# A change to a kernel

A Trainium2 kernel in raw Bass. Each change is traced through the code before it is run; then its result is given, and at the end why.

## The inputs

From the reference program:

~~~python
D_MODEL = 1024
BATCH = 1
SEQ = 512
DEPTH = 1
D_MIX = D_MODEL
HEAD_DIM = 64
N_Q_HEADS = 8
N_KV_HEADS = 2
Q_PER_KV = N_Q_HEADS // N_KV_HEADS
D_ATTN = N_Q_HEADS * HEAD_DIM
D_CONV = D_MIX - D_ATTN
CONV_WIDTH = 31
WINDOW = 128
BLOCK = 128
N_BUCKETS = 32
MAX_EXACT = N_BUCKETS // 2
MAX_DISTANCE = 128
D_FF = int(math.ceil(8 * D_MODEL / 3 / 256) * 256)
EPS = 1e-6
D_Q = N_Q_HEADS * HEAD_DIM
D_KV = N_KV_HEADS * HEAD_DIM
D_IN = D_Q + 2 * D_KV + 2 * D_CONV
A_GROUPS = 4
A_GROUP_DIM = 128
A_WIDTH = A_GROUPS * A_GROUP_DIM
CHUNK = 128
N_HEADS = 4
HEAD_DIM_2 = 128
B_WIDTH = N_HEADS * HEAD_DIM_2
KV_LATENT = 256
ROT_DIM = HEAD_DIM_2 // 4
IDX_HEADS = 4
IDX_DIM = 64
IDX_ROT = IDX_DIM // 4
TOPK_MAX = 256
Q_BLOCK = 128
ROPE_THETA = 500000.0
N_BRANCHES = 2
PEER_HEADS = 8
PEER_KEY_DIM = 256
PEER_HALF = PEER_KEY_DIM // 2
N_KEYS = 128
N_EXPERTS = N_KEYS * N_KEYS
PEER_TOPK = 16
PEER_BLOCK = 128
IN_WIDTH = sum(SPLITS)
_drawn_inputs = setup_inputs
def setup_inputs(seed=0):
    out = dict(first_inputs(seed))
    for name, value in second_inputs(seed + 1).items():
        if name != "x":
            out[name + "_2"] = value
    return out
def setup_inputs(seed=0):
    import zlib
    import numpy as np
    out = dict(_drawn_inputs(seed))
    spreads = {}
    factors = {'conv_ln_b': 3.159,
     'attn_sinks': 7.174,
     'norm1_g_2': 5.615,
     'v_norm_g_2': 25.198,
     'v_norm_b_2': 24.584,
     'spatial_b_2': 2.785,
     'kv_norm_g_2': 8.0,
     'q_norm_g_2': 8.0,
     'k_norm_g_2': 8.0,
     'norm2_g_2': 56.396}
    for name, (base, spread) in spreads.items():
        noise = np.random.default_rng([zlib.crc32(name.encode()), seed]).standard_normal(out[name].shape)
        drawn = base * np.exp(spread * noise) if base else spread * noise
        out[name] = __import__('jax').numpy.asarray(drawn.astype(out[name].dtype))
    for name, factor in factors.items():
        out[name] = (out[name] * factor).astype(out[name].dtype)
    return out
~~~

## The kernel

This version passes the check below. Parts that the changes do not touch are left out, as marked.

~~~python
import math
from contextlib import ExitStack
import numpy as np
import concourse.bass as bass
from concourse import mybir
F32 = mybir.dt.float32
F32R = mybir.dt.float32r
I32 = mybir.dt.int32
U32 = mybir.dt.uint32
ALU = mybir.AluOpType
ACT = mybir.ActivationFunctionType
AX_X = mybir.AxisListType.X
P = 128
T = 512
NT = T // P
D = 1024
KD = D // P
EPS = 1e-6
NEG = -1e30
TAKEN = -3e38
HD = 64
# ... lines 22 to 25 left out
CC = 4
# ... lines 27 to 29 left out
GR = 4
TOPK = min(256, T // 4)
# ... lines 32 to 48 left out
NQ = 4
# ... lines 50 to 58 left out
NGATHER = 4
# ... lines 60 to 63 left out
RING = 2
# ... lines 65 to 90 left out
def block_pair_kernel(nc, A, onehot_rows, inv_freq, out):
    ctx = ExitStack()
    with ctx:
        def sb(name, shape, dt=F32, scope=ctx):
            return scope.enter_context(nc.sbuf_tensor(name, shape, dt))
        sems = {}
        def s(name):
            if name not in sems:
                sems[name] = ctx.enter_context(nc.semaphore(name))
            return sems[name]
# ... lines 101 to 104 left out
        def wait_full(eng, key):
            n = number[key]
            eng.wait_ge(s(f"full{n % 8}"), n // 8 + 1)
            return banks[n % 8]
        def wait_read(eng, key):
            n = number[key]
            eng.wait_ge(s(f"free{n % 8}"), n // 8 + 1)
        def frees(key):
            return s(f"free{number[key] % 8}")
        units = []
        unit_at = {}
        def unit(key, k, n, parts):
            unit_at[key] = len(units)
            units.append((k, n, parts))
# ... lines 119 to 121 left out
        QT = NH * HD // P
# ... lines 123 to 125 left out
        for kv in range(2):
            cols = win[QT][:, :, kv * HD:(kv + 1) * HD]
# ... lines 128 to 135 left out
        for c in range(KF):
            unit(("wg", c), KD, P, [(0, A["w_gate"][c])])
            unit(("wu", c), KD, P, [(0, A["w_up"][c])])
        DOWN = [(0, 8), (8, 16), (16, KF)]
# ... lines 140 to 152 stand in the diff
            unit(("wa", c), 4, 2 * P, [(0, A["w_a_out_2"][c])])
            unit(("wb", c), 4, 2 * P, [(0, A["w_b_out_2"][c])])
        for c in range(KD):
# ... lines 156 to 164 left out
        def heads_of(i, per):
            first = (i // 2) * 2 * per + i % 2
# ... lines 167 to 169 left out
        ident = sb("ident", [P, P])
# ... lines 171 to 174 left out
        hT = sb("hT", [P, KD, T])
        XH = sb("XH", [P, KD, T], F32R)
        XL = sb("XL", [P, KD, T], F32R)
# ... lines 178 to 180 left out
        xn = sb("xn", [P, RING, T])
# ... lines 182 to 188 left out
        vec_col, at = {}, 0
# ... lines 190 to 218 left out
        with ExitStack() as sc:
            ug = sb("ug", [P, GR, T], F32, sc)
            gt = sb("gt", [P, 2 * KD, T], F32, sc)
            vga = sb("vga", [P, 4, T], F32, sc)
            vv = sb("vv", [P, NT, P], F32, sc)
            qkT = sb("qkT", [P, 5, T], F32, sc)
            qiT = sb("qiT", [P, 3, T], F32, sc)
            rl = sb("rl", [P, 2, T], F32, sc)
            pT2 = sb("pT2", [P, NT, 4, P], F32, sc)
            wT = sb("wT", [P, GR, P], F32, sc)
            wukv = sb("wukv", [P, 2, 2 * P], F32, sc)
            gkv = sb("gkv", [P, 2 * P], F32, sc)
            gqk = sb("gqk", [P, 2, P], F32, sc)
            causal = sb("causal", [P, P], F32, sc)
# ... lines 233 to 239 stand in the diff
            m8 = sb("m8", [P, 8], F32, sc)
        pflat = pT2[:, :, :, :].rearrange("p a b c -> p (a b c)")
        gvb = pflat[:, 0:1024].rearrange("p (a n) -> p a n", a=2)
        wsr = pflat[:, 1024:1536].rearrange("p (g n) -> p g n", g=GR)
        bsb = pflat[:, 1536:2048].rearrange("p (g n) -> p g n", g=GR)
# ... lines 245 to 257 stand in the diff
        gidx = sb("gidx", [P, HS], U32, late)
        ggate = sb("ggate", [P, HS], F32, late)
        gdot = sb("gdot", [P, HS], F32, late)
# ... lines 261 to 309 left out
        def _(pe):
            taken = [0]
            def take(*key):
                n = taken[0]
                taken[0] += 1
                number[key] = n
                if n >= 8:
                    pe.wait_ge(s(f"free{n % 8}"), n // 8)
                return banks[n % 8]
            def full(last, *key):
                last.then_inc(s(f"full{number[key] % 8}"), 1)
            def split(out, wh, wl, xh, xl, first, last, begins=False):
                mm = pe.matmul(out, wh, xh, start=first, stop=False)
                if begins:
                    mm.then_inc(s("w_begun"), 1)
                pe.matmul(out, wh, xl, start=False, stop=False)
                return pe.matmul(out, wl, xh, start=False, stop=last)
            def unit_views(key):
                u = unit_at[key]
# ... lines 329 to 341 stand in the diff
            def tile(unit_key, key, tokens=T, **kw):
                out = take(*key)
                full(project(unit_key, out[:, 0:tokens], tokens=tokens, **kw), *key)
# ... lines 345 to 364 left out
            def first_projections():
# ... lines 366 to 371 left out
                wh, wl = unit_views(("v", 0))
# ... lines 373 to 449 left out
            def feed_forward():
# ... lines 451 to 453 left out
                for c in range(KD):
                    out = take("y", 1, c)
                    for j, (k0, k1) in enumerate(DOWN):
                        wh, wl = unit_views(("wd", c, j))
# ... lines 458 to 469 left out
            def turn_back(i):
                t, half = i // 2, i % 2
                out = take("hn", i)
# ... lines 473 to 479 stand in the diff
                    for t in range(NT):
# ... lines 481 to 509 stand in the diff
                    for t in (2 * i, 2 * i + 1):
                        for j in range(2):
                            if i == 0:
                                wait_read(pe, ("cT", j))
# ... lines 514 to 525 stand in the diff
                    out = take("z", t)
                    for g in range(GR):
# ... lines 528 to 576 stand in the diff
                        for c in (2 * u, 2 * u + 1):
                            out = take(name, c)
                            full(project((name, u), out[:, :], col=(c % 2) * P, x0=4 * j,
                                         ready=("branch_lo", 4 * j) if c == 0 else None), name, c)
# ... lines 581 to 626 left out
            def down():
                outs = {}
                for x in range(NEXP):
# ... lines 630 to 632 left out
                    for t in range(NTD):
                        tok = slice(t * P, (t + 1) * P)
                        for half in range(2):
                            cols = slice(half * 512, half * 512 + 512)
                            if x == 0:
                                outs[t, half] = take("y2", t, half)
                            mm = split(outs[t, half][:, :], GH[:, x % NGA, tok], GL[:, x % NGA, tok],
                                       WH[:, u % NW, cols], WL[:, u % NW, cols], x == 0, x == NEXP - 1,
                                       begins=t == half == 0)
# ... lines 642 to 647 left out
            attention()
            conv_tail()
# ... lines 650 to 656 stand in the diff
            up_and_gates()
            down()
        def store(eng):
            eng.wait_ge(s("rows_used"), 2 * HS)
            eng.dma_start(out[0, TD:T, :], h_nat[:, NTD, :]).then_inc(s("stored"), 16)
            for t in range(NTD):
                for half in range(2):
                    wait_read(eng, ("y2", t, half))
# ... lines 665 to 667 left out
        def _(sp):
# ... lines 669 to 693 left out
            def second_inputs():
# ... lines 695 to 701 left out
                sp.dma_start(gqk[:, 0, :], A["q_norm_g_2"].partition_broadcast(P)).then_inc(s("gains_landed"), 16)
                sp.dma_start(gqk[:, 1, :], A["k_norm_g_2"].partition_broadcast(P)).then_inc(s("gains_landed"), 16)
                sp.dma_start(gvb[:, 0, :], A["v_norm_g_2"].partition_broadcast(P)).then_inc(s("gains_landed"), 16)
                sp.dma_start(gvb[:, 1, :], A["v_norm_b_2"].partition_broadcast(P)).then_inc(s("gains_landed"), 16)
                sp.dma_start(bsb[:, :, :], A["spatial_b_2"].partition_broadcast(P)).then_inc(s("gains_landed"), 16)
                sp.dma_start(wsr[:, :, :], A["spatial_w_2"][0].rearrange("g t s -> t g s")).then_inc(s("wsr_landed"), 16)
# ... lines 708 to 710 left out
            def load_weighing(x):
                if x >= NAG:
                    sp.wait_ge(s("ga"), x - NAG + 1)
                sp.wait_ge(s(f"a_out{x % NAC}"), 16 * (x // NAC + 1))
                sp.dma_start(ar[:, x % NAG, :], ad[x]).then_inc(s(f"ag_landed{x % NAG}"), 16)
# ... lines 716 to 722 stand in the diff
                wait_read(sp, ("wa", c))
                wait_read(sp, ("wb", c))
            sp.wait_ge(s("merged"), KD)
            sp.dma_start(skn[:, :, :], A["peer_subkeys_2"][0].rearrange("h a n d -> n (h a) d")).then_inc(
                s("subkeys_landed"), 16)
            for u in range(unit_at[("u", 0)], unit_at[("u", NEXP - 1)] + 1):
                stream(u)
                if u == unit_at[("wq", 4)]:
                    sp.wait_ge(s("x_lo"), 4 * KD)
                    sp.dma_start(gain_row, A["norm2_row"].partition_broadcast(P)).then_inc(s("gain_row_landed"), 16)
# ... lines 733 to 749 left out
        def _(pool):
# ... lines 751 to 796 left out
        def _(act):
            cast = [0]
            arrived = [0] * NR
            def cast_to(key_or_u, ahead=1):
                u1 = key_or_u if type(key_or_u) is int else unit_at[key_or_u] + ahead
                while cast[0] <= min(u1, len(units) - 1):
                    u = cast[0]
                    k, n, parts = units[u]
                    arrived[u % NR] += 16 * len(parts)
                    act.wait_ge(s(f"w_landed{u % NR}"), arrived[u % NR])
                    if u >= NW:
                        act.wait_ge(s("w_begun"), u - NW + 2)
                    act.activation(WH[:, u % NW, 0:k * n], wraw[:, u % NR, 0:k * n], ACT.Copy).then_inc(s("w_hi"), 1)
                    cast[0] += 1
# ... lines 811 to 933 left out
            def root(dst, src, n, signal):
                act.activation(dst, src, ACT.Sqrt, bias=eps[:, 0:1], scale=1.0 / n).then_inc(s(signal), 1)
            def second_projections():
                high_of_norm(2)
                for f in range(2):
# ... lines 939 to 948 stand in the diff
                    act.activation(vga[:, t, 0:256], src[:, 0:256], ACT.Square, accum_out=css[:, t:t + 1])
                    act.activation(qi[:, t, 0:4, :], src[:, 256:512].rearrange("p (h d) -> p h d", h=4), ACT.Copy)
                    act.activation(ck[:, t, :], src[:, 0:256], ACT.Copy).then_inc(frees(("ci", t)), 1)
                wait_read(act, ("ci", NT - 1))
# ... lines 953 to 1015 stand in the diff
                            wait_full(act, ("yb", b - 1))
                        act.activation(pT2[:, kt, :, :].rearrange("p h q -> p (h q)"), src[:, :], ACT.Copy).then_inc(
                            frees(("pT2", b, kt)), 1)
# ... lines 1019 to 1024 stand in the diff
                for c in range(4):
                    act.activation(XH[:, c, :], ug[:, c, :], ACT.Copy).then_inc(s("branch_hi"), 1)
                wait_read(act, ("yb", NT - 1))
                for c in range(4):
                    act.activation(XH[:, 4 + c, :], qkT[:, c, :], ACT.Copy).then_inc(s("branch_hi"), 1)
                cast_to(("wb", 3))
                wait_full(act, ("wb", KD - 1))
                for c in range(KD):
                    act.wait_ge(s("merged"), c + 1)
                    act.activation(XH[:, c, :], y[:, c, :], ACT.Copy).then_inc(s("merged_hi"), 1)
# ... lines 1035 to 1124 left out
            def high_weighed(x):
# ... lines 1126 to 1128 left out
                act.activation(GH[:, x % NGA, :], ga[:, x % 2, :], ACT.Copy).then_inc(s("ga_hi"), 1)
# ... lines 1130 to 1137 left out
            attention()
            conv_tail()
            residual(0, 2, lambda c: ("wo", c))
# ... lines 1141 to 1147 stand in the diff
            up_and_gates()
            down()
        @block.vector
        def _(dve):
            links = [0]
            def link(ins):
                links[0] += 1
                ins.then_inc(s("dve_link"), 1)
                dve.wait_ge(s("dve_link"), links[0])
# ... lines 1157 to 1311 left out
            def angles():
# ... lines 1313 to 1319 left out
                for f in range(2):
# ... lines 1321 to 1327 left out
                    link(dve.tensor_scalar(r, r, quarter * 2 * math.pi, PI_BELOW, ALU.add, ALU.min))
                    dve.tensor_scalar(r, r, -PI_BELOW, None, ALU.max).then_inc(s("angles"), 1)
            def rotate(x, half, at, heads, signal=None):
# ... lines 1331 to 1337 stand in the diff
                link(dve.tensor_tensor(tmp[3], x1, sn, ALU.mult))
                dve.tensor_tensor(x1, tmp[0], tmp[1], ALU.subtract)
                last = dve.tensor_tensor(x2, tmp[2], tmp[3], ALU.add)
                last.then_inc(signal, 1) if signal else link(last)
            def second_projections():
                angles()
                dve.wait_ge(s("gains_landed"), 6 * 16)
                dve.wait_ge(s("c_root"), 1)
                link(dve.reciprocal(crs, crs))
# ... lines 1347 to 1368 stand in the diff
                    wait_read(dve, ("kv", i))
                for t in range(NT):
                    sqs = gt[:, 8 + 2 * t:8 + 2 * t + 2, :].rearrange("p a b -> p (a b)")[:, 0:5 * P].rearrange(
                        "p (h d) -> p h d", h=5)
                    link(dve.tensor_tensor(sqs, qk[:, t, :, :], qk[:, t, :, :], ALU.mult))
                    last = dve.tensor_reduce(kss[:, 5 * t:5 * t + 5], sqs, AX_X, ALU.add)
                last.then_inc(s("k_squares"), 1)
                dve.wait_ge(s("k_root"), 1)
                link(dve.reciprocal(krs, krs))
                for t in range(NT):
                    x = qk[:, t, :, :]
# ... lines 1380 to 1385 stand in the diff
                    z = gt[:, 8 + t, :].rearrange("p (g n) -> p g n", g=GR)
                    dve.tensor_tensor(z, src[:, :].rearrange("p (g n) -> p g n", g=GR), bsb[:, :, :], ALU.add).then_inc(
# ... lines 1388 to 1432 stand in the diff
                    dve.wait_ge(s("branch_hi"), c + 1)
                    dve.tensor_tensor(XL[:, c, :], src, XH[:, c, :].bitcast(F32), ALU.subtract).then_inc(
                        s("branch_lo"), 1)
                for c in range(KD):
                    wait_read(dve, ("gt", c))
                    wait_read(dve, ("gt", KD + c))
                    src = wait_full(dve, ("wa", c))
                    dve.tensor_tensor(y[:, c, :], src[:, :], gt[:, c, :], ALU.mult).then_inc(frees(("wa", c)), 1)
                    src = wait_full(dve, ("wb", c))
                    dve.tensor_tensor(gt[:, KD + c, :], src[:, :], gt[:, KD + c, :], ALU.mult).then_inc(
# ... lines 1443 to 1453 left out
            def best16(src, work, values, indices, made, ranked):
                first, rest, second = {}, {}, {}
# ... lines 1456 to 1650 left out
            def down():
# ... lines 1652 to 1658 left out
                for i in range(2 * NTD):
                    src = wait_full(dve, ("y2", i // 2, i % 2))
                    cols = slice(i % 2 * 512, i % 2 * 512 + 512)
                    dve.tensor_tensor(o_sb[:, i // 2, cols], src[:, :], h_nat[:, i // 2, cols], ALU.add).then_inc(
# ... lines 1663 to 1668 left out
            norm(1, 3, "ffn_pre")
            feed_forward()
# ... lines 1671 to 1677 stand in the diff
            gate_matrices()
            down()
def kernel(**inputs):
# ... lines 1681 to 1685 left out
    def tiles(w, n=P):
        k, cols = w.shape[0] // P, w.shape[1] // n
# ... lines 1688 to 1697 left out
    laid["w_in_2_u"] = tiles(w2[:, 0:512])
# ... lines 1699 to 1721 left out
~~~

## The check

Each version is built for the chip and then run in the instruction-level simulator with its race detector on. The run must end, and the outputs must be finite and agree with the reference within bounds. A version can fail by a data race, a semaphore race, a deadlock, NaN or inf, wrong values, a read of memory that it has not written, or a refusal by the build. The simulator fills memory that was never written with NaN and refuses most reads of bytes that still belong to an earlier tile. The race detector takes semaphore waits and drains, with what follows from them, as order. Queue order serves between TensorE's matmuls and transposes, except in the row-tile case below; on another engine it does not order a compute instruction's write after an earlier compute instruction's read, whatever the distance. It also counts as data races, when nothing orders them, two engines on one PSUM bank and 32-partition quadrant, reads included; two matmuls from different row tiles of one tiling mode into one bank and quadrant; and two Pool instructions in which different Q7 cores both read or both write the same 16 partitions, the cores being counted from each operand's start partition. A wait on an engine's compute instruction covers its earlier compute instructions. Most reads of SBUF or PSUM bytes last written under another tensor's name are refused, padding included.

## Change 1, to the kernel above

~~~diff
--- before.py
+++ after.py
@@ -140,13 +140,13 @@
         for c in range(KD):
             for j, (k0, k1) in enumerate(DOWN):
                 unit(("wd", c, j), k1 - k0, P, [(0, A["w_down"][c][:, k0:k1, :])])
-        for c in range(4):
-            unit(("u2", c), KD, P, [(0, A["w_in_2_u"][c])])
         for n, name in ((2, "ci"), (1, "qn"), (0, "vn")):
             for j in range(4):
                 unit((name, j), 2, 512, [(0, A["w_in_2_vqc"][n][:, 2 * j:2 * j + 2, :])])
             if name == "ci":
                 unit(("kw", 0), KD, 68, [(0, A["w_in_2_kw"][0])])
+                for c in range(4):
+                    unit(("u2", c), KD, P, [(0, A["w_in_2_u"][c])])
         for c in range(16):
             unit(("gt", c), KD, P, [(0, A["w_in_2_gates"][c])])
         for c in range(4):
@@ -233,7 +233,8 @@
             ck = sb("ck", [P, NT, 2 * P], F32, sc)
             widx = sb("widx", [P, NT, 4], F32, sc)
             cosin = sb("cosin", [P, 2, NT, NROT], F32, sc)
-            st2 = sb("st2", [P, 96], F32, sc)
+            st2 = sb("st2", [P, 112], F32, sc)
+            isc1 = sb("isc1", [P, 2 * P], F32, sc)
             posi = sb("posi", [P, NT], I32, sc)
             posf = sb("posf", [P, NT], F32, sc)
             invb = sb("invb", [P, NROT], F32, sc)
@@ -245,13 +246,18 @@
         yflat = y[:, :, :].rearrange("p a b -> p (a b)")
         qk = yflat[:, 0:NT * 5 * P].rearrange("p (t h d) -> p t h d", t=NT, h=5)
         qi = yflat[:, NT * 5 * P:NT * 5 * P + NT * 6 * HD].rearrange("p (t h d) -> p t h d", t=NT, h=6)
-        isc, madd = xn[:, 0, :], xn[:, 1, :]
+        xnflat = xn[:, :, :].rearrange("p a n -> p (a n)")
+        isc = [causal[:, :], isc1[:, :], xnflat[:, 0:3 * P], xnflat[:, 3 * P:7 * P]]
+        kwT = rl[0:68, 1, :]
+        vflat = vga[:, :, :].rearrange("p a n -> p (a n)")
+        att = [vflat[:, at:at + 4 * (b + 1) * P].rearrange("p (h n) -> p h n", h=4)
+               for b, at in enumerate((0, 4 * P, 0, 0))]
         cnT = sq
         def rt_angle(f):
             return rt[:, f * P:f * P + NT * NROT]
         css, kss, vsum, vss = st2[:, 0:4], st2[:, 4:24], st2[:, 24:28], st2[:, 28:32]
         crs, krs, vrs, nmean = st2[:, 32:36], st2[:, 36:56], st2[:, 56:60], st2[:, 60:64]
-        amax, ansum, arec = st2[:, 64:68], st2[:, 68:72], st2[:, 72:76]
+        amax, ansum, arec = ([st2[:, at + 16 * b:at + 4 + 16 * b] for b in range(2)] for at in (64, 68, 72))
         vmean = st2[:, 76:80]
         late = ctx.enter_context(ExitStack())
         ac = sb("ac", [P, NAC, TD], F32, late)
@@ -329,13 +335,13 @@
                 k, n, _ = units[u]
                 wait_low(pe, u)
                 return [w[:, u % NW, 0:k * n].rearrange("p (k n) -> p k n", k=k) for w in (WH, WL)]
-            def project(key, out, k0=0, col=0, first=True, last=True, x0=0, ready=None, tokens=T):
+            def project(key, out, k0=0, col=0, cols=P, first=True, last=True, x0=0, ready=None, tokens=T):
                 wh, wl = unit_views(key)
                 n = units[unit_at[key]][0]
                 for k in range(n):
                     if ready:
                         pe.wait_ge(s(ready[0]), ready[1] + k + 1)
-                    mm = split(out, wh[:, k, col:col + P], wl[:, k, col:col + P], XH[:, x0 + k, 0:tokens],
+                    mm = split(out, wh[:, k, col:col + cols], wl[:, k, col:col + cols], XH[:, x0 + k, 0:tokens],
                                XL[:, x0 + k, 0:tokens],
                                first and k == 0, last and k == n - 1, begins=k == 0 and col == 0)
                 return mm
@@ -473,7 +479,7 @@
                 for k in range(4):
                     mm = pe.transpose(out[:, k * P:(k + 1) * P], hT[:, half * 4 + k, t * P:(t + 1) * P], ident[:, :])
                 full(mm, "hn", i)
-            def natural(name, key0):
+            def natural(name, between):
                 outs = [take(name, t) for t in range(NT)]
                 for j in range(4):
                     wh, wl = unit_views((name, j))
@@ -481,29 +487,51 @@
                         tok = slice(t * P, (t + 1) * P)
                         for i in range(2):
                             k = 2 * j + i
+                            if name == "ci" and t == 0:
+                                pe.wait_ge(s("x_lo"), 2 * KD + k + 1)
                             mm = split(outs[t][:, :], XH[:, k, tok], XL[:, k, tok], wh[:, i, :], wl[:, i, :], k == 0,
                                        k == KD - 1, begins=t == i == 0)
                         if j == 3:
                             full(mm, name, t)
-            def second_projections():
-                for c in range(4):
-                    tile(("u2", c), ("u2", c), ready=("x_lo", 2 * KD) if c == 0 else None)
-                natural("ci", 1536)
+                    if j in between:
+                        index_scores(between[j])
+            def u2(c):
+                tile(("u2", c), ("u2", c))
+            def index_keys():
                 out = take("kw", 0)
-                wh, wl = unit_views(("kw", 0))
+                full(project(("kw", 0), out[0:68, :], cols=68), "kw", 0)
+                u2(0)
+                wait_read(pe, ("kw", 0))
+                out = take("kwn", 0)
                 for t in range(NT):
-                    for k in range(KD):
-                        mm = split(out[:, t * 68:(t + 1) * 68], XH[:, k, t * P:(t + 1) * P], XL[:, k, t * P:(t + 1) * P],
-                                   wh[:, k, :], wl[:, k, :], k == 0, k == KD - 1, begins=t == k == 0)
-                full(mm, "kw", 0)
-                natural("qn", 1024)
+                    mm = pe.transpose(out[:, t * 68:(t + 1) * 68], kwT[:, t * P:(t + 1) * P], ident[0:68, 0:68])
+                full(mm, "kwn", 0)
+            def index_scores(b):
+                n = (b + 1) * P
+                if b == 1:
+                    for h in range(3):
+                        wait_read(pe, ("iT", h))
+                for h in range(4):
+                    out = take("ix", b, h)
+                    half = slice((h % 2) * HD, (h % 2) * HD + HD)
+                    full(pe.matmul(out[:, 0:n], qiT[half, h // 2, b * P:(b + 1) * P], qiT[half, 2, 0:n], start=True,
+                                   stop=True), "ix", b, h)
+            def index_transposes():
+                pe.wait_ge(s("rotated"), 1)
+                for h in range(3):
+                    out = take("iT", h)
+                    for t in range(NT):
+                        mm = pe.transpose(out[:, t * P:(t + 1) * P],
+                                          qi[:, t, 2 * h:2 * h + 2, :].rearrange("p h d -> p (h d)"), ident[:, :])
+                    full(mm, "iT", h)
+            def latent():
                 pe.wait_ge(s("cn_made"), NT)
                 for j in range(2):
                     out = take("cT", j)
                     for t in range(NT):
                         mm = pe.transpose(out[:, t * P:(t + 1) * P], ck[:, t, j * P:(j + 1) * P], ident[:, :])
                     full(mm, "cT", j)
-                natural("vn", 512)
+            def keys_and_values():
                 pe.wait_ge(s("wukv_landed"), 32)
                 for i in range(2):
                     out = take("kv", i)
@@ -514,12 +542,31 @@
                             mm = pe.matmul(out[:, (t % 2) * 256:(t % 2) * 256 + 256], cnT[:, j, t * P:(t + 1) * P],
                                            wukv[:, j, :], start=j == 0, stop=j == 1)
                     full(mm, "kv", i)
-            def second_transposes():
+            def second_projections():
+                natural("ci", {})
+                index_keys()
+                u2(1)
+                u2(2)
+                index_transposes()
+                latent()
+                u2(3)
+                index_scores(1)
+                keys_and_values()
+                natural("qn", {0: 2, 1: 3})
                 pe.wait_ge(s("spatial_masked"), 1)
                 out = take("wT", 0)
                 for g in range(GR):
                     mm = pe.transpose(out[:, g * P:(g + 1) * P], wsr[:, g, :], ident[:, :])
                 full(mm, "wT", 0)
+                natural("vn", {})
+            def head_transposes():
+                pe.wait_ge(s("rotated"), 2)
+                for h in range(5):
+                    out = take("hT", h)
+                    for t in range(NT):
+                        mm = pe.transpose(out[:, t * P:(t + 1) * P], qk[:, t, h, :], ident[:, :])
+                    full(mm, "hT", h)
+            def spatial():
                 wait_read(pe, ("wT", 0))
                 for t in range(NT):
                     pe.wait_ge(s("v_normed"), t + 1)
@@ -528,49 +575,50 @@
                         mm = pe.matmul(out[:, g * P:(g + 1) * P], vga[:, t, g * P:(g + 1) * P], wT[:, g, :],
                                        start=True, stop=True)
                     full(mm, "z", t)
-                pe.wait_ge(s("rotated"), 2)
-                for h in range(3):
-                    out = take("iT", h)
-                    for t in range(NT):
-                        mm = pe.transpose(out[:, t * P:(t + 1) * P],
-                                          qi[:, t, 2 * h:2 * h + 2, :].rearrange("p h d -> p (h d)"), ident[:, :])
-                    full(mm, "iT", h)
-                for h in range(5):
-                    out = take("hT", h)
-                    for t in range(NT):
-                        mm = pe.transpose(out[:, t * P:(t + 1) * P], qk[:, t, h, :], ident[:, :])
-                    full(mm, "hT", h)
+            def gates(first, end):
+                for c in range(first, end):
+                    tile(("gt", c), ("gt", c))
+            def sparse_scores(b):
+                n = (b + 1) * P
+                if b == 0:
+                    for h in range(5):
+                        wait_read(pe, ("hT", h))
+                for h in range(4):
+                    out = take("at", b, h)
+                    full(pe.matmul(out[:, 0:n], qkT[:, h, b * P:(b + 1) * P], qkT[:, 4, 0:n], start=True, stop=True),
+                         "at", b, h)
+            def sparse_values(b):
+                pe.wait_ge(s("probs2"), b + 1)
+                for kt in range(b + 1):
+                    out = take("pT2", b, kt)
+                    for h in range(4):
+                        mm = pe.transpose(out[:, h * P:(h + 1) * P], att[b][:, h, kt * P:(kt + 1) * P], ident[:, :])
+                    full(mm, "pT2", b, kt)
+                out = take("yb", b)
+                for kt in range(b + 1):
+                    wait_read(pe, ("pT2", b, kt))
+                    mm = pe.matmul(out[:, :], vv[:, kt, :], pT2[:, kt, :, :].rearrange("p h q -> p (h q)"),
+                                   start=kt == 0, stop=kt == b)
+                full(mm, "yb", b)
             def sparse_attention():
-                for b in range(NT):
-                    n = (b + 1) * P
-                    tok = slice(b * P, (b + 1) * P)
-                    if b == 0:
-                        for h in range(3):
-                            wait_read(pe, ("iT", h))
-                        for h in range(5):
-                            wait_read(pe, ("hT", h))
-                    for h in range(4):
-                        out = take("ix", b, h)
-                        half = slice((h % 2) * HD, (h % 2) * HD + HD)
-                        full(pe.matmul(out[:, 0:n], qiT[half, h // 2, tok], qiT[half, 2, 0:n], start=True, stop=True),
-                             "ix", b, h)
-                    for h in range(4):
-                        out = take("at", b, h)
-                        full(pe.matmul(out[:, 0:n], qkT[:, h, tok], qkT[:, 4, 0:n], start=True, stop=True), "at", b, h)
-                    for c in range(4):
-                        tile(("gt", 4 * b + c), ("gt", 4 * b + c))
-                    pe.wait_ge(s("probs2"), b + 1)
-                    for kt in range(b + 1):
-                        out = take("pT2", b, kt)
-                        for h in range(4):
-                            mm = pe.transpose(out[:, h * P:(h + 1) * P], vga[:, h, kt * P:(kt + 1) * P], ident[:, :])
-                        full(mm, "pT2", b, kt)
-                    out = take("yb", b)
-                    for kt in range(b + 1):
-                        wait_read(pe, ("pT2", b, kt))
-                        mm = pe.matmul(out[:, :], vv[:, kt, :], pT2[:, kt, :, :].rearrange("p h q -> p (h q)"),
-                                       start=kt == 0, stop=kt == b)
-                    full(mm, "yb", b)
+                head_transposes()
+                gates(0, 1)
+                spatial()
+                gates(1, 4)
+                sparse_scores(0)
+                gates(4, 5)
+                sparse_scores(1)
+                gates(5, 6)
+                sparse_values(0)
+                gates(6, 7)
+                sparse_values(1)
+                gates(7, 10)
+                sparse_scores(2)
+                gates(10, 12)
+                sparse_values(2)
+                sparse_scores(3)
+                gates(12, 16)
+                sparse_values(3)
             def merge_and_out():
                 for u in range(KD // 2):
                     for j, name in enumerate(("wa", "wb")):
@@ -650,7 +698,6 @@
             mix_out()
             feed_forward()
             second_projections()
-            second_transposes()
             sparse_attention()
             merge_and_out()
             choose_experts()
@@ -716,7 +763,7 @@
                 sp.dma_start(gr[:, x % NAG, :], gd[x]).then_inc(
                     s(f"ag_landed{x % NAG}"), 16)
             for u in range(6, unit_at[("u", 0)]):
-                if u == unit_at[("u2", 0)] + 2:
+                if u == unit_at[("ci", 0)] + 2:
                     second_inputs()
                 stream(u)
             for c in range(KD):
@@ -939,10 +986,6 @@
                     act.wait_ge(s("angles"), f + 1)
                     act.activation(cosin[:, f, :, :].rearrange("p t n -> p (t n)"), rt_angle(f), ACT.Sin).then_inc(
                         s("trig"), 1)
-                for c in range(4):
-                    cast_to(("u2", c))
-                    src = wait_full(act, ("u2", c))
-                    act.activation(ug[:, c, :], src[:, :], ACT.Gelu_apprx_tanh).then_inc(frees(("u2", c)), 1)
                 cast_to(("ci", 3))
                 for t in range(NT):
                     src = wait_full(act, ("ci", t))
@@ -953,63 +996,84 @@
                 root(crs, css, 256, "c_root")
                 cast_to(("kw", 0))
                 src = wait_full(act, ("kw", 0))
+                act.activation(kwT[:, :], src[0:68, :], ACT.Copy).then_inc(frees(("kw", 0)), 1)
+                def u2(c):
+                    cast_to(("u2", c))
+                    src = wait_full(act, ("u2", c))
+                    act.activation(ug[:, c, :], src[:, :], ACT.Gelu_apprx_tanh).then_inc(frees(("u2", c)), 1)
+                def index_relu(b):
+                    n = (b + 1) * P
+                    for h in range(4):
+                        src = wait_full(act, ("ix", b, h))
+                        if b > 1 or h >= 2:
+                            act.wait_ge(s("index_added"), 4 * (b - 1) + h - 1)
+                        act.activation(rl[:, h % 2, 0:n], src[:, 0:n], ACT.Relu, scale=HD ** -0.5).then_inc(
+                            frees(("ix", b, h)), 1)
+                u2(0)
+                src = wait_full(act, ("kwn", 0))
                 kw = src[:, 0:NT * 68].rearrange("p (t n) -> p t n", t=NT)
                 act.activation(qi[:, :, 4, :], kw[:, :, 0:64], ACT.Copy)
-                act.activation(widx[:, :, :], kw[:, :, 64:68], ACT.Copy, scale=0.5).then_inc(frees(("kw", 0)), 1)
+                act.activation(widx[:, :, :], kw[:, :, 64:68], ACT.Copy, scale=0.5).then_inc(frees(("kwn", 0)), 1)
+                u2(1)
+                u2(2)
+                for h in range(3):
+                    src = wait_full(act, ("iT", h))
+                    act.activation(qiT[:, h, :], src[:, :], ACT.Copy).then_inc(frees(("iT", h)), 1)
+                for j in range(2):
+                    src = wait_full(act, ("cT", j))
+                    act.activation(cnT[:, j, :], src[:, :], ACT.Copy).then_inc(frees(("cT", j)), 1)
+                u2(3)
+                index_relu(1)
+                cast_to(("qn", 0))
+                for i in range(2):
+                    src = wait_full(act, ("kv", i))
+                    kv = src[:, :].rearrange("p (t j n) -> p t j n", t=2, j=2)
+                    act.activation(qk[:, 2 * i:2 * i + 2, 4, :], kv[:, :, 0, :], ACT.Copy)
+                    act.activation(vv[:, 2 * i:2 * i + 2, :], kv[:, :, 1, :], ACT.Copy).then_inc(frees(("kv", i)), 1)
+                index_relu(2)
+                cast_to(("qn", 1))
+                index_relu(3)
                 cast_to(("qn", 3))
                 for t in range(NT):
                     src = wait_full(act, ("qn", t))
                     act.activation(qk[:, t, 0:4, :], src[:, :].rearrange("p (h d) -> p h d", h=4), ACT.Copy).then_inc(
                         frees(("qn", t)), 1)
-                for j in range(2):
-                    src = wait_full(act, ("cT", j))
-                    act.activation(cnT[:, j, :], src[:, :], ACT.Copy).then_inc(frees(("cT", j)), 1)
+                src = wait_full(act, ("wT", 0))
+                act.activation(wT[:, :, :], src[:, :].rearrange("p (g n) -> p g n", g=GR), ACT.Copy).then_inc(
+                    frees(("wT", 0)), 1)
+                cast_to(("vn", 1))
+                act.wait_ge(s("k_squares"), 1)
+                root(krs, kss, P, "k_root")
                 cast_to(("vn", 3))
                 act.wait_ge(s("rotated"), 1)
                 for t in range(NT):
                     src = wait_full(act, ("vn", t))
                     act.activation(vga[:, t, :], src[:, :], ACT.Gelu_apprx_tanh, accum_out=vsum[:, t:t + 1]).then_inc(
                         frees(("vn", t)), 1)
-                for i in range(2):
-                    src = wait_full(act, ("kv", i))
-                    kv = src[:, :].rearrange("p (t j n) -> p t j n", t=2, j=2)
-                    act.activation(qk[:, 2 * i:2 * i + 2, 4, :], kv[:, :, 0, :], ACT.Copy)
-                    act.activation(vv[:, 2 * i:2 * i + 2, :], kv[:, :, 1, :], ACT.Copy).then_inc(frees(("kv", i)), 1)
                 act.wait_ge(s("v_mean"), 1)
+                act.wait_ge(s("index_added"), 12)
                 for t in range(NT):
                     act_link(act.activation(rl[:, t % 2, :], vga[:, t, :], ACT.Square, bias=nmean[:, t:t + 1],
                                             accum_out=vss[:, t:t + 1]))
                 root(vrs, vss, T, "v_root")
-                act.wait_ge(s("k_squares"), 1)
-                root(krs, kss, P, "k_root")
-            def second_transposes():
-                src = wait_full(act, ("wT", 0))
-                act.activation(wT[:, :, :], src[:, :].rearrange("p (g n) -> p g n", g=GR), ACT.Copy).then_inc(
-                    frees(("wT", 0)), 1)
-                for h in range(3):
-                    src = wait_full(act, ("iT", h))
-                    act.activation(qiT[:, h, :], src[:, :], ACT.Copy).then_inc(frees(("iT", h)), 1)
+            def sparse_attention():
                 for h in range(5):
                     src = wait_full(act, ("hT", h))
                     act.activation(qkT[:, h, :], src[:, :], ACT.Copy).then_inc(frees(("hT", h)), 1)
-            def sparse_attention():
-                for b in range(NT):
-                    n = (b + 1) * P
-                    for h in range(4):
-                        src = wait_full(act, ("ix", b, h))
-                        if 4 * b + h >= 2:
-                            act.wait_ge(s("index_added"), 4 * b + h - 1)
-                        act.activation(rl[:, h % 2, 0:n], src[:, 0:n], ACT.Relu, scale=HD ** -0.5).then_inc(
-                            frees(("ix", b, h)), 1)
-                    for c in range(4 * b, 4 * b + 4):
+                def gates(first, end):
+                    for c in range(first, end):
                         cast_to(("gt", c))
                         src = wait_full(act, ("gt", c))
+                        if c >= 8:
+                            act.wait_ge(s("gated_u"), NT)
                         act.activation(gt[:, c, :], src[:, :], ACT.Sigmoid).then_inc(frees(("gt", c)), 1)
+                def exps(b):
                     act.wait_ge(s("amax"), b + 1)
                     for h in range(4):
-                        last = act.activation(vga[:, h, 0:n], vga[:, h, 0:n], ACT.Exp, bias=amax[:, h:h + 1],
-                                              accum_out=ansum[:, h:h + 1])
+                        last = act.activation(att[b][:, h, :], att[b][:, h, :], ACT.Exp, bias=amax[b % 2][:, h:h + 1],
+                                              accum_out=ansum[b % 2][:, h:h + 1])
                     last.then_inc(s("exps2"), 1)
+                def values(b):
                     for kt in range(b + 1):
                         src = wait_full(act, ("pT2", b, kt))
                         if kt == 0 and b:
@@ -1019,6 +1083,21 @@
                     src = wait_full(act, ("yb", b))
                     act.activation(qkT[:, 0:4, b * P:(b + 1) * P], src[:, :].rearrange("p (h q) -> p h q", h=4),
                                    ACT.Copy).then_inc(frees(("yb", b)), 1)
+                gates(0, 5)
+                exps(0)
+                exps(1)
+                gates(5, 6)
+                values(0)
+                gates(6, 7)
+                values(1)
+                gates(7, 11)
+                exps(2)
+                gates(11, 12)
+                values(2)
+                gates(12, 13)
+                exps(3)
+                gates(13, 16)
+                values(3)
             def merge_and_out():
                 wait_full(act, ("gt", 2 * KD - 1))
                 act.wait_ge(s("gated_u"), NT)
@@ -1141,7 +1220,6 @@
             feed_forward()
             residual(1, 4, lambda c: ("wd", c, 2))
             second_projections()
-            second_transposes()
             sparse_attention()
             merge_and_out()
             choose_experts()
@@ -1331,7 +1409,7 @@
                 x1, x2 = x[:, :, 0:heads, 0:half], x[:, :, 0:heads, half:2 * half]
                 c, sn = (cosin[:, f, :, at:at + half].unsqueeze(2).to_broadcast([P, NT, heads, half]) for f in range(2))
                 n = NT * heads * half
-                tmp = [vga[:, j, 0:n].rearrange("p (t h d) -> p t h d", t=NT, h=heads) for j in range(4)]
+                tmp = [gt[:, 12 + j, 0:n].rearrange("p (t h d) -> p t h d", t=NT, h=heads) for j in range(4)]
                 dve.tensor_tensor(tmp[0], x1, c, ALU.mult)
                 dve.tensor_tensor(tmp[1], x2, sn, ALU.mult)
                 dve.tensor_tensor(tmp[2], x2, c, ALU.mult)
@@ -1347,22 +1425,33 @@
                 for t in range(NT):
                     dve.scalar_tensor_tensor(out=ck[:, t, :], in0=ck[:, t, :], scalar=crs[:, t:t + 1], in1=gkv[:, :],
                                              op0=ALU.mult, op1=ALU.mult).then_inc(s("cn_made"), 1)
-                wait_read(dve, ("kw", 0))
+                wait_read(dve, ("kwn", 0))
                 dve.wait_ge(s("trig"), 2)
                 rotate(qi, 8, 16, 5)
                 dve.tensor_copy(qi[:, :, 5, :], qi[:, :, 4, :]).then_inc(s("rotated"), 1)
-            def second_norms():
-                for t in range(NT):
-                    wait_read(dve, ("vn", t))
-                link(dve.tensor_scalar(vmean, vsum, 1.0 / T, None, ALU.mult))
-                dve.tensor_scalar(nmean, vmean, -1.0, None, ALU.mult).then_inc(s("v_mean"), 1)
-                dve.wait_ge(s("v_root"), 1)
-                link(dve.reciprocal(vrs, vrs))
-                for t in range(NT):
-                    v = vga[:, t, :]
-                    link(dve.tensor_scalar(v, v, vmean[:, t:t + 1], vrs[:, t:t + 1], ALU.subtract, ALU.mult))
-                    link(dve.tensor_tensor(v, v, gvb[:, 0, :], ALU.mult))
-                    dve.tensor_tensor(v, v, gvb[:, 1, :], ALU.add).then_inc(s("v_normed"), 1)
+            def index_sums(b):
+                n = (b + 1) * P
+                sc = isc[b]
+                for h in range(4):
+                    wait_read(dve, ("ix", b, h))
+                    w = widx[:, b, h:h + 1]
+                    if h == 0:
+                        add = dve.tensor_scalar(sc, rl[:, 0, 0:n], w, None, ALU.mult)
+                    else:
+                        dve.wait_ge(s("index_added"), 4 * (b - 1) + h)
+                        add = dve.scalar_tensor_tensor(out=sc, in0=rl[:, h % 2, 0:n], scalar=w, in1=sc,
+                                                       op0=ALU.mult, op1=ALU.add)
+                    add.then_inc(s("index_added"), 1)
+                dve.wait_ge(s("index_added"), 4 * b)
+                dve.wait_ge(s("causal_made"), 2)
+                link(dve.tensor_tensor(sc[:, b * P:n], sc[:, b * P:n], causal[:, :], ALU.add))
+            def select(b):
+                sc = isc[b]
+                for _ in range(TOPK // 8):
+                    link(dve.max(m8[:, :], sc))
+                    link(dve.match_replace(out=sc, in_to_replace=m8[:, :], in_values=sc, imm_value=TAKEN))
+                link(dve.tensor_scalar(sc, sc, TAKEN / 2, NEG, ALU.is_gt, ALU.mult))
+            def head_norms():
                 for t in range(NT):
                     wait_read(dve, ("qn", t))
                 for i in range(2):
@@ -1380,6 +1469,20 @@
                     link(dve.tensor_tensor(x, x, krs[:, 5 * t:5 * t + 5].unsqueeze(2).to_broadcast([P, 5, P]), ALU.mult))
                     dve.tensor_tensor(x[:, 0:4, :], x[:, 0:4, :], gqk[:, 0:1, :].to_broadcast([P, 4, P]), ALU.mult)
                     link(dve.tensor_tensor(x[:, 4, :], x[:, 4, :], gqk[:, 1, :], ALU.mult))
+                rotate(qk, 16, 0, 5, s("rotated"))
+            def value_norms():
+                for t in range(NT):
+                    wait_read(dve, ("vn", t))
+                link(dve.tensor_scalar(vmean, vsum, 1.0 / T, None, ALU.mult))
+                dve.tensor_scalar(nmean, vmean, -1.0, None, ALU.mult).then_inc(s("v_mean"), 1)
+                dve.wait_ge(s("v_root"), 1)
+                link(dve.reciprocal(vrs, vrs))
+                for t in range(NT):
+                    v = vga[:, t, :]
+                    link(dve.tensor_scalar(v, v, vmean[:, t:t + 1], vrs[:, t:t + 1], ALU.subtract, ALU.mult))
+                    link(dve.tensor_tensor(v, v, gvb[:, 0, :], ALU.mult))
+                    dve.tensor_tensor(v, v, gvb[:, 1, :], ALU.add).then_inc(s("v_normed"), 1)
+            def spatial_gating():
                 for t in range(NT):
                     src = wait_full(dve, ("z", t))
                     tok = slice(t * P, (t + 1) * P)
@@ -1388,45 +1491,48 @@
                         frees(("z", t)), 1)
                     wait_read(dve, ("z", t))
                     dve.tensor_tensor(ug[:, :, tok], ug[:, :, tok], z, ALU.mult).then_inc(s("gated_u"), 1)
-                dve.wait_ge(s("gated_u"), NT)
-                rotate(qk, 16, 0, 5, s("rotated"))
+            def sparse_logits(b):
+                n = (b + 1) * P
+                if b < 2:
+                    dve.wait_ge(s("causal_made"), 2)
+                if b == 0:
+                    for t in range(NT):
+                        wait_full(dve, ("z", t))
+                if b >= 2:
+                    for kt in range(b):
+                        wait_full(dve, ("pT2", b - 1, kt))
+                for h in range(4):
+                    src = wait_full(dve, ("at", b, h))
+                    dve.scalar_tensor_tensor(out=att[b][:, h, :], in0=src[:, 0:n], scalar=P ** -0.5,
+                                             in1=isc[b], op0=ALU.mult, op1=ALU.add).then_inc(
+                                                 frees(("at", b, h)), 1)
+                for h in range(4):
+                    wait_read(dve, ("at", b, h))
+                link(dve.tensor_reduce(amax[b % 2], att[b], AX_X, ALU.max))
+                dve.tensor_scalar(amax[b % 2], amax[b % 2], -1.0, None, ALU.mult).then_inc(s("amax"), 1)
+            def sparse_probs(b):
+                dve.wait_ge(s("exps2"), b + 1)
+                link(dve.reciprocal(arec[b % 2], ansum[b % 2]))
+                dve.tensor_tensor(att[b], att[b], arec[b % 2].unsqueeze(2).to_broadcast([P, 4, (b + 1) * P]),
+                                  ALU.mult).then_inc(s("probs2"), 1)
             def sparse_attention():
-                for b in range(NT):
-                    n = (b + 1) * P
-                    sc = isc[:, 0:n]
-                    for h in range(4):
-                        wait_read(dve, ("ix", b, h))
-                        w = widx[:, b, h:h + 1]
-                        if h == 0:
-                            add = dve.tensor_scalar(sc, rl[:, 0, 0:n], w, None, ALU.mult)
-                        else:
-                            dve.wait_ge(s("index_added"), 4 * b + h)
-                            add = dve.scalar_tensor_tensor(out=sc, in0=rl[:, h % 2, 0:n], scalar=w, in1=sc,
-                                                           op0=ALU.mult, op1=ALU.add)
-                        add.then_inc(s("index_added"), 1)
-                    dve.wait_ge(s("index_added"), 4 * b + 4)
-                    if b == 0:
-                        dve.wait_ge(s("causal_made"), 2)
-                        link(dve.tensor_copy(madd[:, 0:n], causal[:, :]))
-                    else:
-                        link(dve.tensor_tensor(sc[:, b * P:n], sc[:, b * P:n], causal[:, :], ALU.add))
-                        for _ in range(TOPK // 8):
-                            link(dve.max(m8[:, :], sc))
-                            link(dve.match_replace(out=sc, in_to_replace=m8[:, :], in_values=sc, imm_value=TAKEN))
-                        link(dve.tensor_scalar(madd[:, 0:n], sc, TAKEN / 2, NEG, ALU.is_gt, ALU.mult))
-                    for h in range(4):
-                        src = wait_full(dve, ("at", b, h))
-                        dve.scalar_tensor_tensor(out=vga[:, h, 0:n], in0=src[:, 0:n], scalar=P ** -0.5,
-                                                 in1=madd[:, 0:n], op0=ALU.mult, op1=ALU.add).then_inc(
-                                                     frees(("at", b, h)), 1)
-                    for h in range(4):
-                        wait_read(dve, ("at", b, h))
-                    link(dve.tensor_reduce(amax, vga[:, :, 0:n], AX_X, ALU.max))
-                    dve.tensor_scalar(amax, amax, -1.0, None, ALU.mult).then_inc(s("amax"), 1)
-                    dve.wait_ge(s("exps2"), b + 1)
-                    link(dve.reciprocal(arec, ansum))
-                    dve.tensor_tensor(vga[:, :, 0:n], vga[:, :, 0:n], arec.unsqueeze(2).to_broadcast([P, 4, n]),
-                                      ALU.mult).then_inc(s("probs2"), 1)
+                index_sums(1)
+                index_sums(2)
+                index_sums(3)
+                select(1)
+                head_norms()
+                value_norms()
+                select(2)
+                spatial_gating()
+                sparse_logits(0)
+                sparse_logits(1)
+                sparse_probs(0)
+                sparse_probs(1)
+                select(3)
+                sparse_logits(2)
+                sparse_probs(2)
+                sparse_logits(3)
+                sparse_probs(3)
             def merge_and_out():
                 for c in range(KD):
                     src = ug[:, c, :] if c < 4 else qkT[:, c - 4, :]
@@ -1671,7 +1777,6 @@
             residual(1, 4, "ffn_post")
             norm(2, 5, "norm1")
             second_projections()
-            second_norms()
             sparse_attention()
             merge_and_out()
             choose_experts()
~~~

### Trace

1. The diff in order.
 - Units: `("u2", c)` moves from before `ci` to after `kw`.
 - Allocation: `st2` grows from 96 to 112 columns, and `isc1` is new at [P, 256].
 - Views: `isc` becomes four views (`causal`, `isc1`, two of `xn`). `kwT` is `rl[0:68, 1, :]`, `att` is four views of `vga`, and `amax/ansum/arec` are doubled.
 - `project` gains `cols`.
 - PE: `natural(name, between)` can run `index_scores` between its steps. `kw` is projected transposed into 68 partitions and turned back as `kwn`. Index transposes, latent, keys and values, head transposes, spatial, gates and sparse attention are reordered.
 - SP: `second_inputs` triggers on `ci` instead of `u2`.
 - ACT: evacuations are reordered to match, with `index_relu`, `exps` and `values` split out.
 - DVE: `rotate` scratch moves to `gt[:, 12:16]`. `index_sums`, `select`, `head_norms`, `value_norms`, `spatial_gating`, `sparse_logits` and `sparse_probs` are split out.

2. Unit order. The unit list is now `ci` 0..3, `kw`, `u2` 0..3, `qn`, `vn`, `gt`. PE consumes `natural("ci", {})`, `index_keys` (`kw`, then `u2(0)`), `u2(1)`, `u2(2)`, `u2(3)`, `natural("qn", ...)`, `vn`, gates, which is the same order. ACT casts with `ahead=1`: `cast_to(("ci", 3))` reaches `kw`, `cast_to(("kw", 0))` reaches `u2` 0, and `u2(3)` reaches `qn` 0. The `begins` conditions still fire once per unit. `ci` 0 takes the index that `u2` 0 had, so the SP trigger keeps its unit number. The waits inside `stream` and `second_inputs` are left out.

3. View bounds. `xn` is [P, 2, 512], 1024 columns; `isc[2]` takes 0:384 and `isc[3]` takes 384:896, which are disjoint. `att[0]` is `vflat` 0:512, `att[1]` is 512:1536, `att[2]` is 0:1536 and `att[3]` is 0:2048, within 2048. The doubled statistics end at 72+4+16 = 92, below 112, and the first copy ends at 76, where `vmean` starts. The space growth is 64 + 1024 bytes per partition; the total cannot be formed from the printed lines.

4. `kwT`. Is it written before PE transposes it, and not overwritten too soon? ACT copies `src[0:68, :]` and increments `frees(("kw", 0))`; PE has `wait_read(pe, ("kw", 0))` before the transposes. `ident[0:68, 0:68]` matches 68 input partitions, and each output is [128, 68], 272 columns in all, inside one bank. The next writer of `rl[:, 1, ...]` is `index_relu(1)` at h=1, on ACT after `wait_full(act, ("kwn", 0))`, which covers the transposes. Closed.

5. `index_relu` against `index_sums`. For b=1, h=2 the wait is `index_added` >= 1, after the DVE op that read `rl[:, 0]`. For b=2, h=0 it is >= 3, after b=1's h=2. For b=3, h=3 it is >= 10, and the tenth add is b=3's h=1. Each slot's last reader is covered. DVE's own waits, 4*(b-1)+h, order the chain on `sc`. Closed.

6. `rotate(qi, 8, 16, 5)` has n = 4*5*8 = 160, which fits one `gt` row. It waits `kwn` and `trig`; the `qi` parts written by ACT precede the `kwn` increment. `index_transposes` waits `rotated` >= 1, met by the DVE copy after it. This part closes on its own semaphore.

7. Banks up to `qn`. `take` gives number n, bank n % 8, and for n >= 8 runs `pe.wait_ge(s(f"free{n % 8}"), n // 8)`, so the tile eight takes earlier must have been freed. From `ci` on, PE takes: `ci` 0..3, `kw`, `u2` 0, `kwn`, `u2` 1, `u2` 2, `iT` 0..2, `cT` 0..1, `u2` 3, `ix` 1 (four), `kv` 0..1. ACT evacuates in exactly this order, and none of these needs a later PE step. No cycle arises here.

8. `natural("qn", {0: 2, 1: 3})`. Let the first take of `outs = [take(name, t) for t in range(NT)]` be number m. The four accumulators hold m, m+1, m+2, m+3.
 - j=0: sixteen steps over t and i (three matmuls each); no `full`, since `if j == 3` fails. Then `index_scores(2)` takes m+4..m+7. Those wait for the tiles numbered m-4..m-1, which are `ix(1, 2)`, `ix(1, 3)`, `kv` 0 and `kv` 1. ACT frees them in `index_relu(1)` and the `kv` loop. PE proceeds.
 - j=1: another sixteen, again no `full`. Then `index_scores(3)` takes m+8 for h=0. Its bank is (m+8) % 8 = m % 8, the bank of `outs[0]`. The wait is `free{m % 8}` >= m // 8 + 1.

9. Can that count be met? Each tile is freed once, after its use. Earlier tiles on that bank account for m // 8 increments, so the next must come from `("qn", 0)`. The only printed line freeing it is ACT's copy into `qk[:, t, 0:4, :]`, behind `wait_full(act, ("qn", t))`. That full is incremented by `full(mm, name, t)` under `if j == 3`, which lies behind PE's blocked wait in its own program. PE waits for an increment that needs PE's later instruction.

10. Does ACT offer another way out? ACT runs `index_relu(2)`, `cast_to(("qn", 1))`, then `index_relu(3)`, whose `wait_full(act, ("ix", 3, 0))` needs the blocked matmul. So ACT stops too, before it reaches the `qn` copies. DVE runs `index_sums(1)` and `index_sums(2)`, then waits on `ix(3, 0)` being read. No engine adds to `free{m % 8}`. Four accumulators plus eight score tiles is twelve takes over eight banks, with the first four held open; no timing changes that.

11. An earlier race as a rival? `index_sums(2)` writes `xn` after a wait on an ACT increment that follows ACT's `high_of_norm(2)`. `cnT` is written by ACT after the `cT` full. `cn_made` precedes the latent transposes. The matmuls of `index_scores` with different partition halves each take their own bank. Nothing printed before the stop is unordered.

12. Later parts (the gates' `c >= 8` wait on `gated_u`, the `att` reuse, `spatial`) are not reached. The forecast is a hang on every schedule: PE at the first take of `index_scores(3)`, waiting for the bank of the still-open `("qn", 0)` accumulator.

Verdict before the run: it deadlocks (chance of passing: 3 in 100).

### Result

The version deadlocked.

~~~text
DeadlockException: Deadlock detected!
simulate(): machine quiescent with 41 timeline(s) still parked — deadlock:
  core 0 I-11759: parked on SemWait { wait: SyncWait { sync_type: semaphore, id: 115, ant_name: Some("w_lo"), wait_mode: sem_ge_imm, wait_value: Some(106), wait_reg: None }, receive_overhead_ns: 0 }
  core 0 I-13592: parked on SemWait { wait: SyncWait { sync_type: semaphore, id: 177, ant_name: Some("w_hi"), wait_mode: sem_ge_imm, wait_value: Some(106), wait_reg: None }, receive_overhead_ns: 8 }
  core 0 I-15804: parked on SemWait { wait: SyncWait { sync_type: semaphore, id: 110, ant_name: Some("full5"), wait_mode: sem_ge_imm, wait_value: Some(20), wait_reg: None }, receive_overhead_ns: 4 }
  core 0 I-18850: parked on SemWait { wait: SyncWait { sync_type: semaphore, id: 121, ant_name: Some("free5"), wait_mode: sem_ge_imm, wait_value: Some(20), wait_reg: None }, receive_overhead_ns: 7 }
  core 0 I-3215: parked on SemWait { wait: SyncWait { sync_type: semaphore, id: 121, ant_name: Some("free5"), wait_mode: sem_ge_imm, wait_value: Some(19), wait_reg: None }, receive_overhead_ns: 29 }
[cut]
~~~

## Trying a fix

Steps 8 to 10 found it. `free5` >= 19 is PE's take of tile 157, `("ix", 3, 0)`, so m is 149; `full5` >= 20 and `free5` >= 20 are ACT and DVE awaiting tile 157. The list is cut. `index_scores(3)` must follow the `qn` evacuation.

~~~diff
--- before.py
+++ after.py
@@ -553,5 +553,6 @@
                 index_scores(1)
                 keys_and_values()
-                natural("qn", {0: 2, 1: 3})
+                natural("qn", {0: 2})
+                index_scores(3)
                 pe.wait_ge(s("spatial_masked"), 1)
                 out = take("wT", 0)
@@ -1032,6 +1033,4 @@
                     act.activation(vv[:, 2 * i:2 * i + 2, :], kv[:, :, 1, :], ACT.Copy).then_inc(frees(("kv", i)), 1)
                 index_relu(2)
-                cast_to(("qn", 1))
-                index_relu(3)
                 cast_to(("qn", 3))
                 for t in range(NT):
@@ -1039,4 +1038,5 @@
                     act.activation(qk[:, t, 0:4, :], src[:, :].rearrange("p (h d) -> p h d", h=4), ACT.Copy).then_inc(
                         frees(("qn", t)), 1)
+                index_relu(3)
                 src = wait_full(act, ("wT", 0))
                 act.activation(wT[:, :, :], src[:, :].rearrange("p (g n) -> p g n", g=GR), ACT.Copy).then_inc(
~~~

PE now finishes all `qn` steps holding eight banks, and ACT's copies free tiles 149 to 152 before the scores of block 3 take those banks. `index_relu(3)` still precedes the wait for `k_squares`, so DVE can reach `head_norms`. Tile numbers are unchanged, and the later takes show no cycle. The risk is a hidden race in the phases the first run never reached, such as the aliased views of `vga` or left-out lines over the shifted layout. Chance of passing: 80 in 100.

The patched version passed the check.

The run confirms the patch: PE closes the `qn` accumulators before `index_scores(3)` takes their banks, and no later cycle or race showed. It was not run on a chip. The patch cures the fault and gives up one overlap, the scores of block 3 inside `qn`; those of block 2 stay. "`index_scores(3)` must follow" is too strong: one score group fits beside four accumulators, so by the bank count the scores of block 2 could have moved ahead of `qn` instead. "Holding eight banks" counts too many at the end: `index_relu(2)` frees the four score tiles before ACT casts `qn` 2 and 3, so PE finishes `qn` with only the four accumulators held.

## Why change 1 failed

The deciding rule is the code's own bank counting: `take` waits for the tile eight takes earlier, so that tile's `full` must not stand behind the wait. Before the change `natural` took no bank between opening its accumulators and closing them. A chip would hang too (not run), since the awaited increment stands behind the wait; the Trainium skill's page "Debugging Trainium Hangs" lists unsatisfiable semaphore waits among causes.

The trace in hindsight. The trace's forecast was right, and steps 8 to 10 decided it. Step 8 is false in its count: "sixteen steps over t and i" and "another sixteen". `for t in range(NT)` with `for i in range(2)` gives 4 * 2 = 8 calls of `split`, 24 matmuls, per j. The finding does not depend on it. Step 7's claim that no later PE step is needed rests in part on `NW`, which is not printed, and step 11 partly on left-out users of `xn`. The failing run did not reach the later gates, the `att` reuse or `spatial`; the patched version ran through them and passed.

To carry over. When work that takes banks from a rotating set is moved inside a loop holding open accumulators, count the open tiles plus the takes made before the first accumulator can be freed. Once that count passes the number of banks, check which instruction must free the reused one.
